# A change to a kernel

A Trainium2 kernel in raw Bass. Each change is traced through the code before it is run; then its result is given, and at the end why.

## The inputs

From the reference program:

~~~python
D_MODEL = 2048
BATCH = 1
SEQ = 512
DEPTH = 1
DEC_BATCH = 8
DEC_SEQ = 4
PAST_LEN = 4096
PAGE_SIZE = 128
HEAD_DIM = 128
N_META = 16
H_ATT = D_MODEL // 256
H_CONV = D_MODEL // 512
H_MLSTM = D_MODEL // 512
D_ATT = H_ATT * HEAD_DIM
D_CONV = H_CONV * HEAD_DIM
D_MLSTM = H_MLSTM * HEAD_DIM
D_MIX = D_ATT + D_CONV + D_MLSTM
CONV_WIDTH = 3
D_FF = 4 * D_MODEL
Q_BLOCK = 128
CHUNK = 128
D_IN = 3 * D_ATT + 3 * D_CONV + 4 * D_MLSTM + 2 * H_MLSTM
ALPHA = (2 * DEPTH) ** 0.25
BETA_INIT = (8 * DEPTH) ** -0.25
SB_SCALE = HEAD_DIM ** -0.5
SB_BIAS_INIT = -6.0
MLSTM_K_SCALE = HEAD_DIM ** -0.5
LN_EPS = 1e-5
RMS_EPS = 1e-6
kernel_name = 'hymba_sb_conv_mlstm_step'
_drawn_inputs = setup_inputs
def setup_inputs(seed: int = 0) -> dict:
    key = jax.random.key(seed)
    ks = jax.random.split(key, 23)
    f32 = jnp.float32
    n_pages = PAST_LEN // PAGE_SIZE
    n_phys = (DEC_BATCH * n_pages * 5) // 4
    def nrm(k, shape, scale=1.0):
        return jax.random.normal(k, shape, f32) * scale
    page_table = jax.random.permutation(ks[4], n_phys)[: DEC_BATCH * n_pages]
    page_table = page_table.reshape(DEC_BATCH, n_pages).astype(jnp.int32)
    return {
        'x_prompt': nrm(ks[0], (BATCH, SEQ, D_MODEL)),
        'x_sample': nrm(ks[1], (DEC_BATCH, DEC_SEQ, D_MODEL)),
        'cache_k': nrm(ks[2], (DEPTH, n_phys, PAGE_SIZE, H_ATT, HEAD_DIM)),
        'cache_v': nrm(ks[3], (DEPTH, n_phys, PAGE_SIZE, H_ATT, HEAD_DIM)),
        'page_table': page_table,
        'state_conv': nrm(ks[5], (DEPTH, DEC_BATCH, CONV_WIDTH - 1, D_CONV)),
        'state_C': nrm(ks[6], (DEPTH, DEC_BATCH, H_MLSTM, HEAD_DIM, HEAD_DIM), 0.1),
        'state_n': nrm(ks[7], (DEPTH, DEC_BATCH, H_MLSTM, HEAD_DIM), 0.1),
        'state_m': nrm(ks[8], (DEPTH, DEC_BATCH, H_MLSTM)),
        'meta_tokens': nrm(ks[9], (N_META, D_MODEL)),
        'w_in': nrm(ks[10], (DEPTH, D_MODEL, D_IN), D_MODEL ** -0.5),
        'sb_bias': SB_BIAS_INIT + nrm(ks[22], (DEPTH, H_ATT), 0.1),
        'conv_w': nrm(ks[11], (DEPTH, CONV_WIDTH, D_CONV), CONV_WIDTH ** -0.5),
        'b_i': nrm(ks[12], (DEPTH, H_MLSTM), 0.1),
        'b_f': 3.0 + nrm(ks[13], (DEPTH, H_MLSTM), 0.5),
        'g_mix': 1.0 + nrm(ks[14], (DEPTH, D_MIX), 0.05),
        'w_out': nrm(ks[15], (DEPTH, D_MIX, D_MODEL), BETA_INIT * D_MIX ** -0.5),
        'ln1_g': 1.0 + nrm(ks[16], (DEPTH, D_MODEL), 0.05),
        'ln1_b': nrm(ks[17], (DEPTH, D_MODEL), 0.02),
        'w_up': nrm(ks[18], (DEPTH, D_MODEL, D_FF), D_MODEL ** -0.5),
        'w_down': nrm(ks[19], (DEPTH, D_FF, D_MODEL), BETA_INIT * D_FF ** -0.5),
        'ln2_g': 1.0 + nrm(ks[20], (DEPTH, D_MODEL), 0.05),
        'ln2_b': nrm(ks[21], (DEPTH, D_MODEL), 0.02),
    }
def setup_inputs(seed=0):
    import zlib
    import numpy as np
    out = dict(_drawn_inputs(seed))
    spreads = {}
    factors = {'ln1_b': 2.687, 'ln2_b': 2.772}
    for name, (base, spread) in spreads.items():
        noise = np.random.default_rng([zlib.crc32(name.encode()), seed]).standard_normal(out[name].shape)
        drawn = base * np.exp(spread * noise) if base else spread * noise
        out[name] = __import__('jax').numpy.asarray(drawn.astype(out[name].dtype))
    for name, factor in factors.items():
        out[name] = (out[name] * factor).astype(out[name].dtype)
    return out
~~~

## The kernel

This version passes the check below. Parts that the changes do not touch are left out, as marked.

~~~python
import math
from contextlib import ExitStack
import concourse.bass as bass
from concourse import mybir
F32 = mybir.dt.float32
F32R = mybir.dt.float32r
I32 = mybir.dt.int32
ALU = mybir.AluOpType
ACT = mybir.ActivationFunctionType
P = 128
D = 2048
KT = D // P
KH = KT // 2
# ... lines 14 to 21 left out
TM = T - NMETA
# ... lines 23 to 103 left out
def phase_project(nc, dram, keep):
# ... lines 105 to 107 left out
    RAW, WH, STAGE = 3, 3, 3
    XT = 4 * NTT
    with ExitStack() as ctx:
# ... lines 111 to 151 left out
        raw_full = [sem(f"raw_full{i}") for i in range(RAW)]
        stored = [sem(f"stored{i}") for i in range(STAGE)]
# ... lines 154 to 169 left out
        def is_stored(eng, u):
            eng.wait_ge(stored[place(u) % STAGE], 16 * (place(u) // STAGE + 1))
        w_in = dram["w_in"][0].rearrange("(k p) n -> p k n", p=P)
        def load_w(eng, n):
# ... lines 174 to 179 left out
            else:
                p, part = pair_and_part(n)
                src = w_in[:, CK * part:CK * part + CK, 2 * P * p:2 * P * (p + 1)]
                out = raw[n % RAW][:, :, :]
            eng.dma_start(out, src).then_inc(raw_full[n % RAW], 16)
        @block.sync
        def _(sp):
# ... lines 187 to 259 left out
            for i in range(STAGE):
                sp.wait_ge(stored[i], 16 * len(range(i, NUNIT, STAGE)))
        @block.gpsimd
        def _(po):
            G_ = nc.gpsimd
            G_.memset(ident[:, :], 0.0).then_inc(consts, 1)
# ... lines 266 to 279 left out
            G_.tensor_scalar(page_of_row[:, :], page_of_row[:, :], 32.0, None, ALU.mult).then_inc(consts, 1)
            po.wait_ge(consts, 4)
            G_.tensor_tensor(key_rows[:, :], page_of_row[:, :], lane[:, :], ALU.add).then_inc(consts, 1)
            po.wait_ge(consts, 5)
            with nc.allow_non_contiguous_dma("128 words"):
                bias = dram["sb_bias"]
                for j in range(NJ):
                    for w in range(4):
                        for g in range(2):
                            row = 32 * j + 8 * w + NQ * g
                            po.dma_start(brow[row:row + NQ, :], bass.AP(bias.tensor, bias.offset + 2 * j + g, [[0, NQ], [1, 1]]))\
                                .then_inc(small_in, 16)
# ... lines 292 to 303 left out
            G_.memset(mask_tail, 1.0).then_inc(consts, 1)
            G_.memset(mask_lt, 1.0).then_inc(consts, 1)
# ... lines 306 to 312 left out
            G_.memset(mask_tail[0:NMETA, 512:TP], 1.0).then_inc(consts, 1)
# ... lines 314 to 321 left out
        def _(pe):
# ... lines 323 to 349 left out
            def chunk(n):
# ... lines 351 to 356 left out
                else:
                    p, part = pair_and_part(n)
# ... lines 359 to 434 left out
        def _(ac):
            A = nc.scalar.activation
            def high(n):
                ac.wait_ge(raw_full[n % RAW], 16 * (n // RAW + 1))
                if n >= WH:
                    ac.wait_ge(chunk_done, n - WH + 1)
                A(wh[n % WH][:, :, :], raw[n % RAW][:, :, :], ACT.Copy).then_inc(hi_done, 1)
# ... lines 442 to 451 left out
            def evac(u):
# ... lines 453 to 461 left out
                if n >= STAGE:
                    ac.wait_ge(stored[n % STAGE], 16 * (n // STAGE))
# ... lines 464 to 469 left out
            def store(u):
                n = place(u)
                ac.wait_ge(evac_done, n + 1)
                ac.dma_start(dram["prj_scratch"][u], stage[n % STAGE][:, :]).then_inc(stored[n % STAGE], 16)
# ... lines 474 to 486 left out
            def probabilities(b, half):
                ac.wait_ge(qk_done, NSTEP * b + 4 * half + 4)
                if b == 0 and half == 0:
                    ac.wait_ge(small_in, 16 * 8 * NJ)
# ... lines 491 to 544 left out
        def _(dv):
# ... lines 546 to 550 left out
            def low(n):
                dv.wait_ge(hi_done, n + 1)
                V.tensor_tensor(wl[n % WH][:, :, :], raw[n % RAW][:, :, :], wh[n % WH][:, :, :].bitcast(F32),
                                ALU.subtract).then_inc(lo_done, 1)
            low(0)
            for n in range(XT):
# ... lines 557 to 559 left out
                V.tensor_tensor(xl[:, 4 * g:4 * g + 4, t0:t0 + r], BANKS[n % 8][:, 0:4 * r].rearrange("p (k r) -> p k r", k=4),
                                xh[:, 4 * g:4 * g + 4, t0:t0 + r].bitcast(F32), ALU.subtract).then_inc(xl_done, 1)
# ... lines 562 to 645 left out
def phase_mix(nc, dram, keep, rest):
# ... lines 647 to 649 left out
    with ExitStack() as ctx:
# ... lines 651 to 740 left out
        def _(sp):
# ... lines 742 to 770 left out
            rows = dram["gate_scratch"]
            for m in range(HM):
                sp.dma_start(m_row[:, m, :], every_partition(rows[m, 0:T], T)).then_inc(rows_in, 16)
                sp.dma_start(sbc[:, m, :], every_partition(rows[m, T:T + NS], NS)).then_inc(rows_in, 16)
# ... lines 775 to 1125 left out
        def _(dv):
# ... lines 1127 to 1250 left out
            dv.wait_ge(small_in, 16 * (1 + HC))
# ... lines 1252 to 1278 left out
            V.tensor_tensor(rs_lo[:, :], rs, rs_hi[:, :].bitcast(F32), ALU.subtract).then_inc(rs_done, 1)
# ... lines 1280 to 1288 left out
        def _(po):
            G_ = nc.gpsimd
# ... lines 1291 to 1304 left out
            G_.memset(ones[:, :], 1.0).then_inc(consts, 1)
            with nc.allow_non_contiguous_dma("a few hundred words"):
                po.dma_start(g_mix[:, :], dram["g_mix"][0].rearrange("(k p) -> p k", p=P)).then_inc(small_in, 16)
                for c in range(HC):
                    po.dma_start(convw[:, c, :], dram["conv_w"][0, :, c * P:(c + 1) * P].rearrange("j p -> p j"))\
                        .then_inc(small_in, 16)
            G_.memset(eps[:, :], RMS_EPS).then_inc(consts, 1)
            G_.memset(pick[:, :], 0.0).then_inc(consts, 1)
            po.wait_ge(consts, 4)
            G_.memset(pick[:, 31:32], 1.0).then_inc(consts, 1)
# ... lines 1315 to 1352 left out
def phase_out(nc, dram, keep, big):
# ... lines 1354 to 1356 left out
    with ExitStack() as ctx:
# ... lines 1358 to 1384 left out
        raw_full = [sem(f"raw_full{i}") for i in range(2)]
# ... lines 1386 to 1395 left out
        def _(sp):
            w_out = dram["w_out"][0].rearrange("(k p) n -> p k n", p=P)
            w_up = dram["w_up"][0].rearrange("(k p) n -> p k n", p=P)
            def load_w(n):
                src, u = (w_out, n % KT) if n < NPASS else (w_up, n - NPASS)
                for i, ks in enumerate(HALF_K):
                    sp.wait_ge(lo_done, 2 * (n - 2) + i + 1)
                    sp.dma_start(raw[n % 2][:, ks, :], src[:, ks, u * P:(u + 1) * P]).then_inc(raw_full[n % 2], 16)
            def load_x(j):
                c, u = divmod(j, KT)
                if j >= 2:
                    sp.wait_ge(y_done, j - 1)
# ... lines 1408 to 1410 left out
            for i in range(2):
                sp.sem_inc(raw_full[i], 32)
                load_x(i)
            load_w(2)
            with nc.allow_non_contiguous_dma("three vectors of the width"):
                for n, name in enumerate(("ln1_g", "ln1_b")):
                    sp.dma_start(vecs[:, n, :], dram[name][0].rearrange("(k p) -> p k", p=P)).then_inc(small_in, 16)
# ... lines 1418 to 1421 left out
            for i in range(2):
                sp.wait_ge(raw_full[i], 32 * (KT + 2))
        @block.gpsimd
        def _(po):
            G_ = nc.gpsimd
            G_.memset(eps[:, 1:2], LN_EPS).then_inc(consts, 1)
            for c, cols in enumerate(HALVES):
                for n in range(KT - 1):
                    po.wait_ge(y_done, KT * c + n + 1)
# ... lines 1431 to 1439 left out
        def _(pe):
# ... lines 1441 to 1445 left out
            def unit(j):
                c = j // KT
                pe.wait_ge(lo_done, 2 * (j + 1))
                if j >= 2:
                    pe.wait_ge(y_done, j - 1)
# ... lines 1451 to 1466 left out
            def mean(c):
# ... lines 1468 to 1470 left out
                pe.wait_ge(y_done, KT * (c + 1))
# ... lines 1472 to 1512 left out
        def _(ac):
            A = nc.scalar.activation
            def split_part(n, i):
                if i == 0:
                    ac.wait_ge(raw_full[n % 2], 32 * (n // 2 + 1))
# ... lines 1518 to 1520 left out
            def split(n):
                for i in range(2):
                    split_part(n, i)
            def high(h, c):
                A(cell(xh, h, c), hT[:, h, HALVES[c]], ACT.Copy).then_inc(hh_done, 1)
# ... lines 1526 to 1549 left out
            for j in range(NPASS - 1):
# ... lines 1551 to 1565 left out
                if j == KT + 1:
                    deviation(0)
                    ac.wait_ge(small_in, 32)
# ... lines 1569 to 1579 left out
            ac.wait_ge(raw_full[0], 32 * (KT + 2))
# ... lines 1581 to 1583 left out
        def _(dv):
# ... lines 1585 to 1590 left out
            def split(n):
                for i in range(2):
                    split_part(n, i)
            def low(n, k, c):
                dv.wait_ge(hh_done, n + 1)
                V.tensor_tensor(cell(xl, k, c), hT[:, k, HALVES[c]], cell(xh, k, c).bitcast(F32), ALU.subtract).then_inc(hl_done, 1)
            def residual(j):
# ... lines 1598 to 1602 left out
                V.scalar_tensor_tensor(out, xr[j % 2][:, 1, :], ALPHA, out, ALU.mult, ALU.add).then_inc(y_done, 1)
            def from_centre(n, c):
# ... lines 1605 to 1607 left out
                dv.wait_ge(y_done, KT * c + n + 1)
# ... lines 1609 to 1616 left out
            def off_centre(c):
                off, mean = centre[:, HALVES[c]], shift[:, HALVES[c]]
                dv.wait_ge(shift_done, 2 * c + 2)
                V.tensor_tensor(off, mean, off, ALU.subtract).then_inc(stat_done, 1)
# ... lines 1621 to 1643 left out
            for j in range(NPASS - 1):
                c, u = divmod(j, KT)
                residual(j)
                if j == 0:
                    dv.wait_ge(stat_done, 1)
                    dv.wait_ge(sd1_done, 1)
                    V.tensor_tensor(root_lo[:, :], rs[:, HALVES[1]], root_hi[:, :].bitcast(F32), ALU.subtract).then_inc(stat_done, 1)
# ... lines 1651 to 1696 left out
            V.tensor_tensor(ring_l[0], raw[0][:, HALF_K[0], :], ring_h[0].bitcast(F32), ALU.subtract).then_inc(lo_done, 1)
# ... lines 1698 to 1702 left out
def phase_ff(nc, dram, keep, big):
# ... lines 1704 to 1707 left out
    UP, DOWN = 7, 4
    FIRST = 2 * DOWN
    BY_FREE = (0, 2, 1, 3)
# ... lines 1711 to 1714 left out
    W = HALF_M
    Q = [raw[i // 2][:, KH * (i % 2):KH * (i % 2) + KH, :] for i in range(4)]
    all_raw = keep["raw"][:, :, :, :].rearrange("p a k n -> p (a k n)")
    with ExitStack() as ctx:
# ... lines 1719 to 1722 left out
        B11, T1, B21, B22, T2, T3, T4 = range(7)
        WHOLE = {}
        PRODUCTS = ((0, B11), (3, T4), (1, B21), (3, T2), (0, T1), (2, T3), (1, B22))
        BANK_OF = (0, 3, 1, 0, 2, 0, 2)
        OPENS = (0, 1, 2, 4)
        NT, WIDE = 4, 512
        def over(name, shape, at, dt=F32):
            return nc.alloc_sbuf_tensor_at("ff_" + name, shape, dt, offset=at)
        for x in (T1, T2, T3, T4):
            WHOLE[x] = over(f"whole{x}", [P, KH, W], region + (COMBO_AT[x] + 1) * COMBO)[:, :, :]
        NARROW, GAP = CH * P, (KH - CH) * P
        left_over = [over(f"left_over{i}", [P, 3, KH * P], keep["raw_at"] + 4 * (4 * KH * P - GAP + 3 * KH * P * i))[:, :, 0:GAP] for i in range(2)]
# ... lines 1735 to 1738 left out
        SUMS = ("T1", "T3", "T2", "T4")
        COMBOS = 7
        PLACE = (6, 3, 4, 2, 0, 1, 5)
        made = [base[:, KT * T - 4 * W:KT * T + 4 * W], over("made1", [P, 8 * W], U_AT)[:, :]]
        split = [[base[:, (2 * i + j) * COMBOS * W:(2 * i + j + 1) * COMBOS * W] for j in range(2)] for i in range(2)]
# ... lines 1744 to 1750 left out
        gain_s, offset_s, rows, out_s = (over(f"sample{i}", [P, WIDE], spare_at + 8 * D + 4 * i * WIDE)[:, :] for i in range(4))
# ... lines 1752 to 1757 left out
        fourth_h, fourth_l = (over(f"fourth_{i}", [P, KH, P], fourth_at + 4 * i * KH * P, F32R)[:, :, :] for i in range(2))
        X = [[G[2 * i + d // 2][:, d % 2, :] for d in range(DOWN)] for i in range(2)]
        SAMPLE = MEAN = X[1][3]
        QUARTERS = [slice(WIDE * d, WIDE * (d + 1)) for d in range(DOWN)]
# ... lines 1762 to 1764 left out
             "out 3.0", "out 3.1", "out 3.2", "out 3.3"))}
        ACT_AT = {x: n + 1 for n, x in enumerate(
            ("ident_a", "select", "rows", "sd s", "sd 0", "norm s", "sd 1", "sd 2", "sd 3"))}
        PE_AT = {"rows": 1, "mean": 2, "var": 3}
        POOL_AT = {"eps": 1, "half 0": 2, "half 1": 3, "part_sum": 4}
        raw_full = [sem(f"raw_full{i}") for i in range(4)]
        five_full = [sem(f"five_full{i}") for i in range(7)]
        spilled = [sem(f"spilled{i}") for i in range(2)]
# ... lines 1773 to 1782 stand in the diff
        FIRST_ADDS = KT
        def part(slot, kp):
            h, c = divmod(slot, 2)
            return y[:, KH * h + 2 * kp:KH * h + 2 * kp + 2, HALVES[c]]
        def pair(x, i, kp):
            return x[i][:, 2 * kp:2 * kp + 2, :]
        def first_tile(t):
            return (t + KH) % KT
        def last_raw(d):
            return flat(Q[LAST_FREE[d]]).rearrange("p (k n) -> p k n", k=FB)
        def tokens(t):
            return slice(P * t, P * (t + 1))
        def base_of(g):
            return FIRST + UP * g
        def product_at(g, n):
            return DOWN + UP * g + n + 1
# ... lines 1799 to 1805 left out
        def weights_of(g, role):
            return Q[role] if g < NUP else ROLE[role][(g - NUP) % 2]
        def weights_in(g, role):
            if g < NUP:
                return raw_full[role], 16 * (g + 2)
# ... lines 1811 to 1832 left out
        def y_adds(v):
            return FIRST_ADDS + 7 * v
        u2_end = made[half_of(LAST_BLK)][:, 4 * W:8 * W].rearrange("p (a n) -> p a n", a=FB)
        @block.sync
        def _(sp):
# ... lines 1838 to 1840 left out
            def load_up(q, b):
                sp.dma_start(Q[q], w_up[:, KH * (q % 2):KH * (q % 2) + KH, (FB * b + q // 2) * P:(FB * b + q // 2 + 1) * P])\
                    .then_inc(raw_full[q], 16)
            def load_down(q, b, t):
                sp.dma_start(flat(Q[q]).rearrange("p (k n) -> p k n", k=FB), w_down[:, FB * b:FB * (b + 1), t * P:(t + 4) * P])\
                    .then_inc(raw_full[q], 16)
            def load_role(g, role):
# ... lines 1848 to 1851 left out
                k0, cols = 1 + CH * chunk, slice((2 * p + role // 2) * P, (2 * p + role // 2 + 1) * P)
# ... lines 1853 to 1858 left out
            def spill(b):
                i = half_of(b)
                chunk, k = divmod(b - 1, CH)
                sp.wait_ge(combo_lo, b)
                for j in range(2):
                    sp.dma_start(dram["u_scratch"][chunk, j, :, :, k, :].rearrange("c p t -> p c t"),
                                 split[i][j].rearrange("p (c t) -> p c t", c=COMBOS)).then_inc(spilled[i], 16)
            def fill_window(chunk, n, j):
                at = 2 * COMBOS * chunk + 2 * n + j
                sp.dma_start(window[:, at % NSLOTS, :, :].bitcast(F32), dram["u_scratch"][chunk, j, PLACE[n]])\
                    .then_inc(win_in[n], 16)
            def refill_y(p):
                if p >= 2:
                    sp.wait_ge(y_done, y_adds(p - 2) + 1)
                sp.dma_start(y[:, 2 * p:2 * p + 2, :], dram["y_scratch"][:, 2 * p:2 * p + 2, :]).then_inc(y_in[p % 2], 16)
# ... lines 1874 to 1900 stand in the diff
            g = NUP - 1
            def fill_first(product, places):
                sp.wait_ge(up_done, product_at(g, product))
                for at in places:
                    fill_window(0, at // 2, at % 2)
            for i in range(2):
                sp.wait_ge(spilled[i], 32 * (CH // 2))
            fill_first(0, (0, 1))
# ... lines 1909 to 1918 left out
            sp.wait_ge(y_out, 16 * NSPILL)
# ... lines 1920 to 1927 left out
            sp.wait_ge(up_done, product_at(g, 6))
# ... lines 1929 to 1931 left out
            for v in range(NVISIT - 1):
# ... lines 1933 to 1940 left out
                if more and border:
                    sp.wait_ge(up_done, product_at(g, 0))
# ... lines 1943 to 1946 left out
                if more and border:
                    for n in range(early + 1, COMBOS):
                        sp.wait_ge(up_done, product_at(g, n - early))
                        for j in range(2):
                            fill_window(chunk + 1, n, j)
                elif more and 3 <= p < 3 + early:
                    if p == 3:
                        for i in range(2):
                            sp.wait_ge(spilled[i], 32 * (CH // 2) * (chunk + 2))
                        sp.wait_ge(up_done, product_at(g - 4, 6))
# ... lines 1957 to 1965 left out
                if v == NVISIT - NPAIR + 1:
                    sp.wait_ge(up_done, product_at(NGRP - NPAIR - 1, 6))
                    for out_all, out_rows, name in ((gain, gain_s, "ln2_g"), (offset, offset_s, "ln2_b")):
                        sp.dma_start(out_all, every_partition(dram[name], D)).then_inc(small_in, 16)
                        for d in range(DOWN):
                            piece = dram[name][:, QUARTERS[d]]
                            sp.dma_start(out_rows[NS * d:NS * (d + 1), :], bass.AP(piece.tensor, piece.offset, [[0, NS], [1, WIDE]]))\
                                .then_inc(small_in, 16)
# ... lines 1974 to 1979 left out
            sp.wait_ge(end_dve, DVE_AT["out s"])
            for d in range(DOWN):
                sp.dma_start(ys[:, QUARTERS[d]], out_s[NS * d:NS * (d + 1), :]).then_inc(stored, 16)
            for t in range(NT - 1):
                sp.wait_ge(end_dve, DVE_AT[f"out {t}"])
                sp.dma_start(yp[tokens(t), :], out[t]).then_inc(stored, 16)
            for d in range(DOWN):
                sp.wait_ge(end_dve, DVE_AT[f"out 3.{d}"])
                sp.dma_start(yp[tokens(3), QUARTERS[d]], out[3][:, QUARTERS[d]]).then_inc(stored, 16)
            for q in range(4):
                sp.wait_ge(raw_full[q], 16 * NBLK)
            sp.wait_ge(stored, 16 * (DOWN + NT - 1 + DOWN))
        @block.tensor
        def _(pe):
# ... lines 1994 to 1998 left out
            def up_plain():
                for n, q in enumerate(BY_FREE):
                    pe.wait_ge(lo_done, n + 1)
                    m, h = q // 2, q % 2
                    for c in range(2):
                        for k in range(KH):
                            last = third(G[2 + m][:, c, 0:HALF_M], ring_h[n % RING][:, k, :], ring_l[n % RING][:, k, :], HI[2 * h + c][:, k, :],
                                         LO[2 * h + c][:, k, :], h == 0 and k == 0, h == 1 and k == KH - 1)
                    last.then_inc(up_done, 1)
            def down_first():
                for d in range(DOWN):
                    n = DOWN + d
                    pe.wait_ge(lo_done, n + 1)
                    if d == 0:
                        pe.wait_ge(low_done, 1)
                    w_hi, w_lo = (flat(x[n % RING]).rearrange("p (k n) -> p k n", k=FB) for x in (ring_h, ring_l))
                    for i in range(4):
                        t = 4 * d + i
                        if t >= 2:
                            pe.wait_ge(y_done, t - 1)
                        else:
                            pe.wait_ge(copied, t + 1)
                        for c, cols in enumerate(HALVES):
                            for k in range(FB):
                                last = third(G[t % 2][:, c, 0:HALF_M], w_hi[:, k, i * P:(i + 1) * P], w_lo[:, k, i * P:(i + 1) * P],
                                             uh[:, k, cols], ul[:, k, cols], k == 0, k == FB - 1)
                        last.then_inc(down_ps, 1)
            def seven(g):
                banks, wide = banks_of(g), g < NUP
# ... lines 2028 to 2033 stand in the diff
                        elif g == 1:
                            pe.wait_ge(y_done, FIRST_ADDS)
                        elif g < NUP + 2:
                            pe.wait_ge(added, 3 * (g - 1))
                            pe.wait_ge(copied, 4 + 4 * (g - 1))
                        else:
                            pe.wait_ge(y_done, y_adds(v - 1))
                    elif wide and n in (3, 5, 6):
                        pe.wait_ge(copied, 4 + 4 * g + {3: 1, 5: 3, 6: 4}[n])
                    elif n in (3, 5, 6):
                        pe.wait_ge(y_done, y_adds(v) + {3: 1, 5: 4, 6: 5}[n])
                    if wide:
                        hi, lo, nk = HI[x], LO[x], KH
# ... lines 2047 to 2057 left out
                    last.then_inc(up_done, 1)
            def samples():
                pe.wait_ge(relu_done, NBLK)
                for d in range(DOWN):
                    pe.wait_ge(raw_full[LAST_FREE[d]], 16 * NBLK)
                pe.wait_ge(y_done, y_adds(NVISIT))
                for k in range(FB):
                    for d in range(DOWN):
                        mm(SAMPLE[NS * d:NS * (d + 1), :], u2_end[:, 1 - k, NT * P:TM], last_raw(d)[:, k, :], start=(k == 0), stop=False)
                pe.wait_ge(end_act, ACT_AT["ident_a"])
                for j in range(4):
                    for d in range(DOWN):
                        last = mm(SAMPLE[NS * d:NS * (d + 1), j * P:(j + 1) * P], y[:, 4 * d + j, NT * P:TM], ident_a, start=False, stop=(j == 3))
                last.then_inc(sample_ps, 1)
            def over_quarters(n, column):
                mm(MEAN[:, n:n + 1], select, column, start=True, stop=True).then_inc(sample_ps, 1)
            def down_last(base):
                samples()
                pe.wait_ge(combo_lo, LAST_BLK)
                slots = [(ring_h[(base + d) % RING], ring_l[(base + d) % RING]) for d in range(RING)] + [(fourth_h, fourth_l)]
                for t in range(NT):
                    if t >= 2:
                        pe.wait_ge(end_dve, DVE_AT[f"centre {t - 2}"])
                    for d in range(DOWN):
                        if t == 0:
                            pe.wait_ge(lo_done, base + d + 1)
                        if t == 1 and d == 3:
                            pe.wait_ge(end_dve, DVE_AT["scale s"])
# ... lines 2086 to 2091 left out
                        for j in range(4):
                            last = mm(bank[:, j * P:(j + 1) * P], y[:, 4 * d + j, tokens(t)], ident_a, start=False, stop=(j == 3))
                        last.then_inc(down_ps, 1)
                        if t == 0 and d == 2:
                            pe.wait_ge(end_act, ACT_AT["rows"])
                            pe.wait_ge(end_dve, DVE_AT["moments s"])
                            over_quarters(0, mv_s[:, 0:1])
                        if t == 1 and d == 0:
                            pe.wait_ge(end_dve, DVE_AT["square s"])
# ... lines 2101 to 2107 stand in the diff
        @block.scalar
        def _(ac):
            A = nc.scalar.activation
            def high(n, src, wide=True):
                if n >= FIRST + RING:
                    ac.wait_ge(up_done, n - FIRST - RING + DOWN + 1)
                elif n >= DOWN + RING:
                    ac.wait_ge(down_ps, 4 * (n - DOWN - RING + 1))
                elif n >= RING:
                    ac.wait_ge(up_done, n - RING + 1)
                A(ring(ring_h, n, wide), src, ACT.Copy).then_inc(hi_done, 1)
            def take(m, out):
                A(two(out), G[m][:, :, 0:HALF_M], ACT.Copy).then_inc(copied, 1)
            def turn_high(x, kp, made, times):
                ac.wait_ge(made, times)
                A(pair(HI, x, kp), pair(WHOLE, x, kp), ACT.Copy).then_inc(turned, 1)
            for m in range(2):
                take(m, u2[:, m, :])
            ac.sem_inc(hi_done, 1)
            for n in range(1, 3):
                high(n, Q[BY_FREE[n]])
# ... lines 2129 to 2137 stand in the diff
                high(n, Q[BY_FREE[n % 4]])
            ac.wait_ge(up_done, DOWN)
# ... lines 2140 to 2147 stand in the diff
                if n in (0, 1, 2):
                    ac.wait_ge(*weights_in(g, PRODUCTS[n][0]))
                else:
                    ac.wait_ge(sum_done, sums_of(g) + {3: 2, 4: 3, 5: 1, 6: 4}[n])
                high(base_of(g) + n, weights_of(g, PRODUCTS[n][0]), g < NUP)
            def copy(out, bank, g, n):
                ac.wait_ge(up_done, product_at(g, n))
                A(out, bank, ACT.Copy).then_inc(copied, 1)
            def next_high(g, n):
                if g + 1 < NGRP:
                    high_of(g + 1, n)
                else:
                    ac.wait_ge(raw_full[LAST_FREE[n]], 16 * NBLK)
                    ac.wait_ge(lo_done, base_of(NGRP - 1) + 7)
                    high(base_of(NGRP) + n, Q[LAST_FREE[n]])
            def square(b):
                ac.wait_ge(added, 3 * (b - 1))
                A(whole_u(b), whole_u(b), ACT.Relu).then_inc(positive, 1)
                ac.wait_ge(positive, b - 1)
                A(whole_u(b), whole_u(b), ACT.Square).then_inc(relu_done, 1)
            def combos_high(b):
                i = half_of(b)
                ac.wait_ge(sums_made, 4 * b)
                if b <= 2:
                    ac.wait_ge(y_out, 16 * NSPILL)
# ... lines 2173 to 2180 stand in the diff
                if b > 2:
                    ac.wait_ge(combo_lo, b - 2)
                copy(block_u(b, 0, 0), banks[0], g, 0)
                high_of(g, 4)
                if g > 0:
                    square(b - 1)
                high_of(g, 5)
                copy(block_u(b, 1, 0), banks[3], g, 1)
                copy(block_u(b, 0, 1), banks[0], g, 3)
                high_of(g, 6)
# ... lines 2191 to 2195 left out
            for v in range(NVISIT):
                g = NUP + v
                for n in (3, 4):
                    high_of(g, n)
                if v == 0:
                    square(LAST_BLK)
                if v == NVISIT - NPAIR + 1:
                    ac.wait_ge(up_done, product_at(NGRP - NPAIR - 1, 6))
                    A(uh_end, u2_end, ACT.Copy).then_inc(combo_hi, 1)
                for n in (5, 6):
                    high_of(g, n)
                for n in range(3):
                    next_high(g, n)
            ac.wait_ge(raw_full[LAST_FREE[3]], 16 * NBLK)
            A(fourth_h, Q[LAST_FREE[3]], ACT.Copy).then_inc(hi_done, 1)
            A(ident_a, ident[:, :], ACT.Copy, scale=ALPHA).then_inc(end_act, 1)
            ac.wait_ge(end_pool, POOL_AT["part_sum"])
            some = part_sum[:, 64:96]
            A(select.rearrange("p (a n) -> p a n", a=4), bass.AP(some.tensor, some.offset, [some.ap[0], [0, 4], some.ap[1]]),
              ACT.Copy, scale=0.25).then_inc(end_act, 1)
            ac.wait_ge(sample_ps, PE_AT["rows"])
            A(rows, SAMPLE, ACT.Copy).then_inc(end_act, 1)
            def deviation(t):
                ac.wait_ge(end_dve, DVE_AT[f"moments {t}"])
                s = 4 * (t % 2)
                A(mv[:, s + 2:s + 3], mv[:, s + 1:s + 2], ACT.Sqrt, bias=eps).then_inc(end_act, 1)
            ac.wait_ge(sample_ps, PE_AT["var"])
            A(mv_s[:, 4:5], MEAN[:, 1:2], ACT.Sqrt, bias=eps).then_inc(end_act, 1)
            deviation(0)
            ac.wait_ge(end_dve, DVE_AT["scale s"])
            A(out_s, rows, ACT.Identity, scale=mv_s[:, 4:5], bias=mv_s[:, 5:6]).then_inc(end_act, 1)
            for t in range(1, NT):
                deviation(t)
        @block.vector
        def _(dv):
            V = nc.vector
            def low(n, src, wide=True):
                dv.wait_ge(hi_done, n + 1)
                V.tensor_tensor(ring(ring_l, n, wide), src, ring(ring_h, n, wide).bitcast(F32), ALU.subtract).then_inc(lo_done, 1)
            def relu_square(x):
# ... lines 2236 to 2241 stand in the diff
                V.tensor_tensor(out, in0, in1, op).then_inc(sum_done, 1)
            def accumulate(out, in1):
                V.tensor_tensor(out, out, in1, ALU.add).then_inc(added, 1)
            def make(x, in0, in1, op, kp):
                V.tensor_tensor(pair(WHOLE, x, kp), in0, in1, op).then_inc(made_here, 1)
# ... lines 2247 to 2252 stand in the diff
                low(base_of(g) + n, weights_of(g, PRODUCTS[n][0]), g < NUP)
            def next_low(g, n):
                if g + 1 < NGRP:
                    low_of(g + 1, n)
                else:
                    low(base_of(NGRP) + n, Q[LAST_FREE[n]])
            def second_sum(g):
                if g < NGRP:
                    dv.wait_ge(*weights_in(g, 2))
                    combine(weights_of(g, 2), weights_of(g, 0), weights_of(g, 2), ALU.subtract)
            def third_sum(g):
                dv.wait_ge(sum_done, sums_of(g) + 1)
                dv.wait_ge(lo_done, base_of(g) + 2)
                combine(weights_of(g, 3), weights_of(g, 3), weights_of(g, 2), ALU.subtract)
            def first_sum(g):
                dv.wait_ge(sum_done, sums_of(g) + 2)
                combine(weights_of(g, 0), weights_of(g, 0), weights_of(g, 3), ALU.add)
            def fourth_sum(g):
                combine(weights_of(g, 1), weights_of(g, 1), weights_of(g, 3), ALU.subtract)
            dv.sem_inc(lo_done, 1)
            dv.wait_ge(copied, 2)
            relu_square(u2)
            low(1, Q[BY_FREE[1]])
# ... lines 2276 to 2308 stand in the diff
                accumulate(block_u(block_of(g), 0, 1), banks_of(g)[2])
            second_sum(0)
            for g in range(NUP):
                b, banks = block_of(g), banks_of(g)
                third_sum(g)
                if g > 0:
                    last_add(g - 1)
                low_of(g, 2)
                low_of(g, 3)
                first_sum(g)
                fourth_sum(g)
                low_of(g, 4)
                dv.wait_ge(up_done, product_at(g, 2))
                dv.wait_ge(copied, 4 + 4 * g + 1)
                accumulate(block_u(b, 0, 0), banks[1])
                low_of(g, 5)
                low_of(g, 6)
                next_low(g, 0)
                dv.wait_ge(combo_hi, b - 1)
                V.tensor_tensor(split[half_of(b - 1)][1].bitcast(F32R), combos(b - 1), split[half_of(b - 1)][0], ALU.subtract).then_inc(combo_lo, 1)
                dv.wait_ge(up_done, product_at(g, 5))
# ... lines 2330 to 2334 left out
            def to_y(out, src):
                V.scalar_tensor_tensor(out, src, 1.0 / ALPHA, out, ALU.mult, ALU.add).then_inc(y_done, 1)
            def last_to_y(g):
                v = g - NUP
                dv.wait_ge(up_done, product_at(g, 6))
                dv.wait_ge(y_done, y_adds(v) + 4)
                to_y(y[:, 2 * (v % NPAIR), HALVES[1]], banks_of(g)[2])
            for v in range(NVISIT):
# ... lines 2343 to 2348 left out
                low_of(g, 2)
                if v < NPAIR:
                    dv.wait_ge(y_in[p % 2], 16 * (p // 2 + 1))
                dv.wait_ge(up_done, product_at(g, 0))
                to_y(y[:, left, HALVES[0]], banks[0])
                low_of(g, 3)
                first_sum(g)
                fourth_sum(g)
                dv.wait_ge(up_done, product_at(g, 1))
                to_y(y[:, right, HALVES[0]], banks[3])
                low_of(g, 4)
                dv.wait_ge(up_done, product_at(g, 2))
                dv.wait_ge(y_done, y_adds(v) + 1)
                to_y(y[:, left, HALVES[0]], banks[1])
                low_of(g, 5)
                dv.wait_ge(up_done, product_at(g, 3))
                to_y(y[:, left, HALVES[1]], banks[0])
                low_of(g, 6)
                dv.wait_ge(up_done, product_at(g, 4))
                to_y(y[:, right, HALVES[1]], banks[2])
                if v == NVISIT - NPAIR + 1:
                    dv.wait_ge(combo_hi, LAST_BLK)
                    V.tensor_tensor(ul_end, u2_end, uh_end.bitcast(F32), ALU.subtract).then_inc(combo_lo, 1)
                next_low(g, 0)
                second_sum(g + 1)
                dv.wait_ge(up_done, product_at(g, 5))
                dv.wait_ge(y_done, y_adds(v) + 5)
# ... lines 2376 to 2381 left out
            V.tensor_tensor(fourth_l, Q[LAST_FREE[3]], fourth_h.bitcast(F32), ALU.subtract).then_inc(lo_done, 1)
            step = Chain(dv, dve)
            def statistics(t, banks):
                for d in banks:
                    dv.wait_ge(down_ps, KT + DOWN * t + d + 1)
                    ins = V.bn_stats(stats[:, d, :], X[t % 2][d])
                return ins
            def moments(t):
                s = 4 * (t % 2)
                V.bn_aggr(mv[:, s:s + 2], flat(stats[:, :, :])).then_inc(end_dve, 1)
            def centre(t):
                s = 4 * (t % 2)
                dv.wait_ge(end_dve, DVE_AT[f"moments {t}"])
                for i in range(2):
                    last = V.scalar_tensor_tensor(
                        out[t][:, 2 * WIDE * i:2 * WIDE * (i + 1)].rearrange("p (a n) -> p a n", a=2), G[2 * (t % 2) + i][:, :, :], mv[:, s:s + 1],
                        gain[:, 2 * WIDE * i:2 * WIDE * (i + 1)].rearrange("p (a n) -> p a n", a=2), ALU.subtract, ALU.mult)
                last.then_inc(end_dve, 1)
            def root(t):
                s = 4 * (t % 2)
                dv.wait_ge(end_act, ACT_AT[f"sd {t}"])
                step(V.reciprocal(mv[:, s + 2:s + 3], mv[:, s + 2:s + 3]))
            def shift(t):
                s = 4 * (t % 2)
                root(t)
                dv.wait_ge(end_dve, DVE_AT[f"centre {t}"])
                V.scalar_tensor_tensor(out[t], out[t], mv[:, s + 2:s + 3], offset, ALU.mult, ALU.add).then_inc(end_dve, 1)
            dv.wait_ge(small_in, 16 * 2 * (1 + DOWN))
            dv.wait_ge(end_act, ACT_AT["rows"])
            step(V.bn_stats(stats_s[:, 0, :], rows))
            V.bn_aggr(mv_s[:, 0:2], stats_s[:, 0, :]).then_inc(end_dve, 1)
            statistics(0, (0, 1))
            dv.wait_ge(sample_ps, PE_AT["mean"])
            dv.wait_ge(end_dve, DVE_AT["moments s"])
            step(V.tensor_tensor(mv_s[:, 2:3], mv_s[:, 0:1], MEAN[:, 0:1], ALU.subtract))
            V.scalar_tensor_tensor(mv_s[:, 3:4], mv_s[:, 2:3], mv_s[:, 2:3], mv_s[:, 1:2], ALU.mult, ALU.add).then_inc(end_dve, 1)
# ... lines 2418 to 2420 left out
            dv.wait_ge(end_act, ACT_AT["sd s"])
            step(V.reciprocal(mv_s[:, 4:5], mv_s[:, 4:5]))
            V.scalar_tensor_tensor(mv_s[:, 5:6], MEAN[:, 0:1], -1.0, mv_s[:, 4:5], ALU.mult, ALU.mult).then_inc(end_dve, 1)
            statistics(1, (0, 1))
            dv.wait_ge(end_act, ACT_AT["norm s"])
            V.tensor_tensor(out_s, out_s, gain_s, ALU.mult).then_inc(end_dve, 1)
            dv.wait_ge(end_dve, DVE_AT["gain s"])
            V.tensor_tensor(out_s, out_s, offset_s, ALU.add).then_inc(end_dve, 1)
# ... lines 2429 to 2437 left out
            dv.wait_ge(end_dve, DVE_AT["moments 3"])
            for d, cols in enumerate(QUARTERS):
                if d == 3:
                    root(3)
                V.scalar_tensor_tensor(out[3][:, cols], X[1][d], mv[:, 4:5], gain[:, cols], ALU.subtract, ALU.mult).then_inc(end_dve, 1)
            for d, cols in enumerate(QUARTERS):
                dv.wait_ge(end_dve, DVE_AT[f"centre 3.{d}"])
                V.scalar_tensor_tensor(out[3][:, cols], out[3][:, cols], mv[:, 6:7], offset[:, cols], ALU.mult, ALU.add).then_inc(end_dve, 1)
        @block.gpsimd
        def _(po):
# ... lines 2448 to 2458 stand in the diff
                    po.wait_ge(y_out, 16 * NSPILL)
                elif b > 2:
                    po.wait_ge(combo_lo, b - 2)
                made_sum(sum_of(b, "T3"), block_u(b, 1, 1), block_u(b, 0, 1), ALU.subtract)
                made_sum(sum_of(b, "T1"), block_u(b, 0, 1), block_u(b, 0, 0), ALU.subtract)
                po.wait_ge(sums_made, 4 * b - 3)
                made_sum(sum_of(b, "T2"), sum_of(b, "T3"), block_u(b, 0, 0), ALU.add)
                po.wait_ge(sums_made, 4 * b - 1)
                made_sum(sum_of(b, "T4"), block_u(b, 1, 0), sum_of(b, "T2"), ALU.subtract)
            po.wait_ge(up_done, product_at(NGRP - NPAIR - 1, 6))
            G_.memset(eps, LN_EPS).then_inc(end_pool, 1)
            for i in range(2):
                G_.tensor_tensor(part_sum[:, NS * i:NS * (i + 1)], ident[:, 2 * NS * i:2 * NS * i + NS], ident[:, 2 * NS * i + NS:2 * NS * (i + 1)],
                                 ALU.add).then_inc(end_pool, 1)
            po.wait_ge(end_pool, POOL_AT["half 1"])
            G_.tensor_tensor(part_sum[:, 2 * NS:3 * NS], part_sum[:, 0:NS], part_sum[:, NS:2 * NS], ALU.add).then_inc(end_pool, 1)
def phase_mlp(nc, dram, keep):
    with ExitStack() as ctx:
# ... lines 2477 to 2479 left out
        for n, name in (("ring_h", "wh"), ("ring_l", "wl")):
            two_slots, third = keep[name + "0"], ctx.enter_context(nc.sbuf_tensor(f"big_{name}2", [P, KH, P], F32R))
            big[n] = [two_slots[:, 0:KH, :], two_slots[:, KH:KT, :], third[:, :, :]]
        big["at"] = -(-nc.sbuf_base // 32) * 32
        for n, j in (("h", 0), ("l", 1)):
            tiles = [nc.alloc_sbuf_tensor_at(f"big_x{n}{i}", [P, KH, HALF_M], F32R, offset=big["at"] + (at + j) * COMBO)[:, :, :]
# ... lines 2486 to 2527 left out
def kernel(**inputs):
# ... lines 2529 to 2532 left out
    arrays, dram = {}, {}
# ... lines 2534 to 2536 left out
        dram[name] = nc.dram_tensor("in_" + name, a.shape, mybir.dt.from_np(a.dtype), kind="ExternalInput").ap()
    for name, shape in _OUTS:
        dram[name] = nc.dram_tensor("out_" + name, shape, F32, kind="ExternalOutput").ap()
    dram["x_scratch"] = nc.dram_tensor("x_scratch", (2, P, KT, T), F32, kind="Internal").ap()
    dram["prj_scratch"] = nc.dram_tensor("prj_scratch", (NUNIT, P, T), F32, kind="Internal").ap()
    dram["gate_scratch"] = nc.dram_tensor("gate_scratch", (HM, T + NS), F32, kind="Internal").ap()
    dram["y_scratch"] = nc.dram_tensor("y_scratch", (P, KT, TM), F32, kind="Internal").ap()
# ... lines 2544 to 2547 left out
~~~

## The check

Each version is built for the chip and then run in the instruction-level simulator with its race detector on. The run must end, and the outputs must be finite and agree with the reference within bounds. A version can fail by a data race, a semaphore race, a deadlock, NaN or inf, wrong values, a read of memory that it has not written, or a refusal by the build. The simulator fills memory that was never written with NaN and refuses most reads of bytes that still belong to an earlier tile.

## Change 1, to the kernel above

~~~diff
--- before.py
+++ after.py
@@ -1773,10 +1773,10 @@
         win_in = [sem(f"win_in{i}") for i in range(COMBOS)]
         y_in = [sem(f"y_in{i}") for i in range(2)]
         (hi_done, lo_done, up_done, sum_done, copied, added, relu_done, positive, uh_done, low_done, down_ps, y_done, turned,
-         sums_made, combo_hi, combo_lo, y_out, small_in, sample_ps, end_act, end_dve, end_pool, dve, stored, third_made, first_made,
+         sums_made, combo_hi, combo_lo, y_out, small_in, sample_ps, end_act, end_dve, end_pool, dve, stored, first_made,
          made_here) = (
             sem(x) for x in ("hi_done lo_done up_done sum_done copied added relu_done positive uh_done low_done down_ps y_done turned "
-                             "sums_made combo_hi combo_lo y_out small_in sample_ps end_act end_dve end_pool dve stored third_made first_made made_here".split()))
+                             "sums_made combo_hi combo_lo y_out small_in sample_ps end_act end_dve end_pool dve stored first_made made_here".split()))
         block = ctx.enter_context(nc.Block())
         HALVES = [slice(0, HALF_M), slice(HALF_M, TM)]
         NLOW, NSPILL = 17, 4
@@ -1874,27 +1874,22 @@
             for d in range(DOWN):
                 sp.wait_ge(lo_done, d + 1)
                 load_down(BY_FREE[d], 0, first_tile(4 * d))
+            def spill_y(i):
+                rows = slice(KT // NSPILL * i, KT // NSPILL * (i + 1))
+                sp.dma_start(dram["y_scratch"][:, rows, :], y[:, rows, :]).then_inc(y_out, 16)
             for d in range(DOWN):
                 sp.wait_ge(lo_done, DOWN + d + 1)
                 load_role(0, BY_FREE[d])
-            def spill_y(i):
-                rows = slice(KT // NSPILL * i, KT // NSPILL * (i + 1))
-                sp.dma_start(dram["y_scratch"][:, rows, :], y[:, rows, :]).then_inc(y_out, 16)
-            sp.wait_ge(y_done, FIRST_ADDS)
-            spill_y(3)
+            for i in range(NSPILL):
+                sp.wait_ge(y_done, KT // NSPILL * (i + 1))
+                spill_y(first_tile(KT // NSPILL * i) // (KT // NSPILL))
             for g in range(NUP - 1):
                 sp.wait_ge(lo_done, base_of(g) + 5)
                 load_role(g + 1, 0)
-                if g == 0:
-                    spill_y(0)
                 sp.wait_ge(sum_done, sums_of(g) + 4)
                 load_role(g + 1, 3)
-                if g == 0:
-                    spill_y(1)
                 sp.wait_ge(lo_done, base_of(g) + 6)
                 load_role(g + 1, 2)
-                if g == 0:
-                    spill_y(2)
                 sp.wait_ge(lo_done, base_of(g) + 7)
                 load_role(g + 1, 1)
                 spill(g + 1)
@@ -2028,6 +2023,10 @@
                 v = g - NUP
                 for n, (role, x) in enumerate(PRODUCTS):
                     pe.wait_ge(lo_done, base_of(g) + n + 1)
+                    if g == 0 and x == T4:
+                        pe.wait_ge(low_done, NLOW - 4)
+                    elif g == 0 and x == T1:
+                        pe.wait_ge(low_done, NLOW)
                     if n == 0:
                         if g == 0:
                             pe.wait_ge(copied, 4)
@@ -2101,7 +2100,6 @@
                             over_quarters(1, mv_s[:, 3:4])
             up_plain()
             down_first()
-            pe.wait_ge(low_done, NLOW)
             for g in range(NGRP):
                 seven(g)
             down_last(base_of(NGRP))
@@ -2129,9 +2127,9 @@
             ac.wait_ge(relu_done, 1)
             A(uh[:, :, :], u2, ACT.Copy).then_inc(uh_done, 1)
             for kp in range(4):
-                turn_high(T3, kp, third_made, kp + 1)
-                turn_high(T2, kp, made_here, 2 * kp + 1)
-                turn_high(T4, kp, made_here, 2 * kp + 2)
+                turn_high(T3, kp, made_here, 3 * kp + 1)
+                turn_high(T2, kp, made_here, 3 * kp + 2)
+                turn_high(T4, kp, made_here, 3 * kp + 3)
                 n = 3 + kp
                 if n >= 4:
                     ac.wait_ge(raw_full[BY_FREE[n % 4]], 16)
@@ -2140,8 +2138,6 @@
             ac.wait_ge(low_done, 1)
             for m in range(2):
                 take(2 + m, u2[:, 1 - m, :])
-            for kp in range(4):
-                turn_high(T1, kp, first_made, kp + 1)
             ac.wait_ge(raw_full[BY_FREE[3]], 16)
             high(7, Q[BY_FREE[3]])
             def high_of(g, n):
@@ -2173,8 +2169,11 @@
                 else:
                     ac.wait_ge(spilled[i], 32 * ((b - 1) // 2))
                 A(split[i][0].bitcast(F32R), combos(b), ACT.Copy).then_inc(combo_hi, 1)
-            for n in range(3):
-                high_of(0, n)
+            for kp in range(4):
+                if kp % 2 == 0:
+                    high_of(0, kp // 2)
+                turn_high(T1, kp, first_made, kp + 1)
+            high_of(0, 2)
             for g in range(NUP):
                 b, banks = block_of(g), banks_of(g)
                 high_of(g, 3)
@@ -2236,6 +2235,8 @@
                 V.scalar_tensor_tensor(x, x, 0.0, x, ALU.max, ALU.mult).then_inc(relu_done, 1)
             def add_first(t):
                 dv.wait_ge(down_ps, t + 1)
+                if t >= KH and t % 2 == 0:
+                    dv.wait_ge(first_made, (t - KH) // 2 + 1)
                 out = two(y[:, first_tile(t), :])
                 V.scalar_tensor_tensor(out, G[t % 2][:, :, 0:HALF_M], 1.0 / ALPHA, out, ALU.mult, ALU.add).then_inc(y_done, 1)
             def combine(out, in0, in1, op):
@@ -2247,6 +2248,8 @@
             def turn_low(x, kp, n):
                 dv.wait_ge(turned, n)
                 V.tensor_tensor(pair(LO, x, kp), pair(WHOLE, x, kp), pair(HI, x, kp).bitcast(F32), ALU.subtract).then_inc(low_done, 1)
+            def first_make(kp):
+                V.tensor_tensor(pair(WHOLE, T1, kp), part(1, kp), part(0, kp), ALU.subtract).then_inc(first_made, 1)
             def first_low(kp):
                 turn_low(T1, kp, 13 + kp)
             def low_of(g, n):
@@ -2276,33 +2279,46 @@
             dv.wait_ge(uh_done, 1)
             V.tensor_tensor(ul[:, :, :], u2, uh[:, :, :].bitcast(F32), ALU.subtract).then_inc(low_done, 1)
             low(2, Q[BY_FREE[2]])
-            for kp in range(4):
+            def make_three(kp):
                 third, second = (pair(WHOLE, x, kp) for x in (T3, T2))
-                dv.wait_ge(third_made, kp + 1)
+                make(T3, part(3, kp), part(1, kp), ALU.subtract, kp)
+                dv.wait_ge(made_here, 3 * kp + 1)
                 make(T2, third, part(0, kp), ALU.add, kp)
-                dv.wait_ge(made_here, 2 * kp + 1)
+                dv.wait_ge(made_here, 3 * kp + 2)
                 make(T4, part(2, kp), second, ALU.subtract, kp)
+            for kp in range(3):
+                make_three(kp)
                 turn_low(T3, kp, 3 * kp + 1)
-                dv.wait_ge(made_here, 2 * kp + 2)
+                dv.wait_ge(made_here, 3 * kp + 3)
                 turn_low(T2, kp, 3 * kp + 2)
                 turn_low(T4, kp, 3 * kp + 3)
                 low(3 + kp, Q[BY_FREE[(3 + kp) % 4]])
-            for t in range(3):
+            add_first(0)
+            make_three(3)
+            turn_low(T3, 3, 10)
+            add_first(1)
+            dv.wait_ge(made_here, 12)
+            turn_low(T2, 3, 11)
+            turn_low(T4, 3, 12)
+            low(6, Q[BY_FREE[2]])
+            for t in (2, 3, 4):
                 add_first(t)
-            for kp in range(4):
-                first_low(kp)
-                add_first(3 + kp)
             low(7, Q[BY_FREE[3]])
-            add_first(7)
+            for t in (5, 6):
+                add_first(t)
             dv.wait_ge(copied, 4)
             relu_square(u2)
-            add_first(8)
-            low_of(0, 0)
-            for t in (9, 10, 11, 12):
-                add_first(t)
-            low_of(0, 1)
-            for t in (13, 14, 15):
-                add_first(t)
+            add_first(7)
+            dv.wait_ge(up_done, DOWN)
+            for kp in range(4):
+                first_make(kp)
+                for t in (8 + 2 * kp, 9 + 2 * kp):
+                    add_first(t)
+                if kp > 0:
+                    first_low(kp - 1)
+                if kp % 2 == 0:
+                    low_of(0, kp // 2)
+            first_low(3)
             def last_add(g):
                 dv.wait_ge(up_done, product_at(g, 6))
                 dv.wait_ge(copied, 4 + 4 * g + 3)
@@ -2448,11 +2464,6 @@
             G_ = nc.gpsimd
             def made_sum(out, in0, in1, op):
                 G_.tensor_tensor(out, in0, in1, op).then_inc(sums_made, 1)
-            for kp in range(4):
-                G_.tensor_tensor(pair(WHOLE, T3, kp), part(3, kp), part(1, kp), ALU.subtract).then_inc(third_made, 1)
-            po.wait_ge(up_done, DOWN)
-            for kp in range(4):
-                G_.tensor_tensor(pair(WHOLE, T1, kp), part(1, kp), part(0, kp), ALU.subtract).then_inc(first_made, 1)
             for b in range(1, NUP + 1):
                 po.wait_ge(relu_done, b + 1)
                 if b == 1:
~~~

### Trace

1. Hunks in order.
 - Semaphores: `third_made` is dropped from both the tuple and the string.
 - Sync: `spill_y` moves ahead of the `load_role(0, …)` loop. Four spills now wait on `y_done` 4, 8, 12, 16; the interleaved spills at g 0 go.
 - Tensor: `low_done, NLOW` before `seven` becomes two waits inside `seven(0)`, at T4 and T1.
 - Scalar: the T3/T2/T4 turns wait on `made_here` 3kp+1..3. The T1 turns move past `high(7)`, among `high_of(0, 0..2)`.
 - Vector: it makes T3 and T1 itself, `add_first` gains a `first_made` wait, and the sequence is reordered.
 - Pool: the T3 and T1 makes go, with the `up_done, DOWN` wait.

2. Names. The tuple and the string now both end `dve … stored first_made made_here`, so the mapping stays aligned. No printed line still uses `third_made`. `part`, `pair` and `make` exist before use. T3 and T1 become `V.tensor_tensor` with two SBUF inputs on all 128 partitions, so they share a quadrant and meet the VectorE warning of the Trainium skill page "VectorE: DVE Perf Modes".

3. Counts in `made_here`. `make_three(kp)` increments T3, T2, T4 in that order, giving 3kp+1, 3kp+2, 3kp+3. Scalar waits for exactly those: kp 0 is 1, 2, 3; kp 3 is 10, 11, 12. `turned` reaches 12 there, then T1 gives 13 to 16, and `first_low` waits `13 + kp`. The counts agree.

4. Same-engine hazards in `make_three`. The VectorE page says the drain does not make a same-engine read-after-write safe, so waits are needed. T2 reads T3 after `made_here, 3 * kp + 1`. T4 reads T2 after `3 * kp + 2`. `WHOLE[x]` sits at `(COMBO_AT[x] + 1) * COMBO`, the position of the low half, so `turn_low` may write in place. T3's turn then overwrites what T2's make read; that make has finished (3kp+2 waited). T2's turn follows a wait on 3kp+3, so T4's make has finished reading; for kp 3 that is `made_here, 12`. Scalar's reads are covered by `turned`.

5. Does `add_first` overwrite y that a make still needs? `first_tile(t)` is (t+8)%16, so t 0..7 write rows 8..15 and t 8..15 write rows 0..7. `make_three(3)` reads rows 14, 15 and 6, 7. `add_first(0)` and `(1)` write rows 8 and 9, last read by `make_three(0)`, whose completion was waited as `made_here` 3. Rows 10..15 are written after `made_here` 12. Rows 2kp and 2kp+1 are read by `first_make(kp)`; t = 8+2kp waits `first_made` kp+1 and the odd t follows it. T14: (14-8)//2+1 = 4, issued just before. No row is lost.

6. T1's space. `up_plain` reads `HI[2*h+c]` and `LO[2*h+c]`, index 1 included, which is T1. Pool's old `up_done, DOWN` guarded that. Vector now has `dv.wait_ge(up_done, DOWN)` before `first_make(0)`, and Scalar has its own `up_done, DOWN` before the T1 turns. The guard moved with the write.

7. Progress of the first part, RING being 3 slots (`fourth_h` supplies the fourth). `high(3)`..`high(6)` wait `up_done` 1..4; `up_plain` needs `lo_done` up to 4, and `low(3)` comes after `make_three(0)`, whose turns need only `made_here`. `high(4)`..`(6)` wait raw loads issued at `lo_done` 1, 2, 3. `add_first(0)` waits `down_ps` 1: the tensor engine needs `lo_done` 5, given by `low(4)` at kp 1. `add_first(1)` needs `down_ps` 2, free of `y_done`. `low(6)` needs `high(6)`, after turn 12, which `make_three(3)` allows. Nothing circular.

8. Middle part. t 2, 3, 4 need `down_ps` 5; t 4 needs `lo_done` 6 (`low(5)`) and `y_done` 3. `high(7)` waits `down_ps` 4 and loads issued at `lo_done` 4; `take` waits `up_done` 4 and `low_done` 1. So `low(7)` proceeds. t 5, 6, 7 need `down_ps` 8, with t 7 at `y_done` 6. `copied` 4 comes from the takes, before `high(7)`.

9. Last part. kp 0: t 8, 9 need `lo_done` 7 and `y_done` 7, 8. `low_of(0, 0)` needs `high(8)`, which waits `down_ps` 8 and a load issued at `lo_done` 5, and comes before any T1 turn on Scalar. kp 1: `first_low(0)` needs `turned` 13, set after `first_made` 1. kp 2: t 12 needs `lo_done` 8, done. `first_low(1)` needs `turned` 14, `first_made` 2. `low_of(0, 1)` needs `high(9)` with `down_ps` 12, reached. kp 3: `first_low(2)`, then `first_low(3)` at `turned` 16 after `first_made` 4. `high(10)` waits `down_ps` 16, needing `y_done` 14. No cycle; ring slots keep their guards.

10. Is the split `low_done` wait early? The order of increments is ul 1, then twelve for T3/T2/T4 giving 13, then T1 giving 17. PRODUCTS run B11, T4, B21, T2, T1, T3, B22. T4 waits 13, which covers T2 and T3 too; T1 waits 17. B11, B21, B22 are the plain indices 0, 2, 3 that `up_plain` already read. High halves follow transitively, since each `turn_low` waited `turned`.

11. Did the old wait protect PSUM banks? Group 0 opens at `copied` 4, meaning the takes of `G[2]` and `G[3]` are done, while g 1 waits `y_done, FIRST_ADDS`, which fits group 0 lying in `G[2]`/`G[3]` away from `add_first`'s `G[0]`/`G[1]`; `banks_of` is left out. The old `low_done` 17 preceded adds 6 onward anyway, so it never ordered the later adds against group 0.

12. Spills. i = 0..3 spill groups 2, 3, 0, 1, that is rows 8-11, 12-15, 0-3, 4-7, after adds 4, 8, 12, 16. Each group matches its four finished tiles. `y_out` still totals 16·4, and Pool's b 1 sums and `combos_high` (b ≤ 2) wait for all of it. The spills are issued earlier than before, so later writers meet them sooner. Sync blocks on `y_done` 16, and Vector reaches that without `load_role(1, …)`.

13. Pool's remaining loop begins at `relu_done` 2, fed by the second `relu_square`. It has no need of the removed makes: y reads precede adds, spills and `y_out`.

14. Nothing found breaks. The riskiest access is `first_make` writing T1's low space and reading y rows just before they change; `dv.wait_ge(up_done, DOWN)` and the `first_made` wait in `add_first` close it. The forecast is a pass, with the left-out bank and address lines as the residual doubt.

Verdict before the run: it passes the check (chance of passing: 91 in 100).

### Result

The version passed the check. It also gave the right result on a Trainium2 chip.

## Why change 1 passed

A near version deadlocked:

~~~text
DeadlockException: Deadlock detected!
simulate(): machine quiescent with 53 timeline(s) still parked — deadlock:
  core 0 I-20794: parked on SemWait { wait: SyncWait { sync_type: semaphore, id: 217, ant_name: Some("ff_y_done"), wait_mode: sem_ge_imm, wait_value: Some(12), wait_reg: None }, receive_overhead_ns: 0 }
  core 0 I-22007: parked on SemWait { wait: SyncWait { sync_type: semaphore, id: 217, ant_name: Some("ff_y_done"), wait_mode: sem_ge_imm, wait_value: Some(11), wait_reg: None }, receive_overhead_ns: 29 }
~~~

From that version to this one:

~~~diff
--- before.py
+++ after.py
@@ -2141,6 +2141,4 @@
             ac.wait_ge(raw_full[BY_FREE[3]], 16)
             high(7, Q[BY_FREE[3]])
-            for kp in range(4):
-                turn_high(T1, kp, first_made, kp + 1)
             def high_of(g, n):
                 if n in (0, 1, 2):
@@ -2172,6 +2170,9 @@
                     ac.wait_ge(spilled[i], 32 * ((b - 1) // 2))
                 A(split[i][0].bitcast(F32R), combos(b), ACT.Copy).then_inc(combo_hi, 1)
-            for n in range(3):
-                high_of(0, n)
+            for kp in range(4):
+                if kp % 2 == 0:
+                    high_of(0, kp // 2)
+                turn_high(T1, kp, first_made, kp + 1)
+            high_of(0, 2)
             for g in range(NUP):
                 b, banks = block_of(g), banks_of(g)
~~~

The tightest place is the handshake between the Vector and Scalar queues at the end of `down_first`. Vector alternates. After `first_make(0)`, `add_first(8)` and `add_first(9)` it runs `low_of(0, 0)`, which waits `hi_done` 9, the increment of `high_of(0, 0)`. Only then does it reach `first_make(1)`.

The passing version interleaves Scalar the same way. `if kp % 2 == 0:` / `high_of(0, kp // 2)` stands before `turn_high(T1, kp, first_made, kp + 1)`, so `high_of(0, 0)` waits for no T1 make, and `high_of(0, 1)` follows only the turns of kp 0 and 1.

The near version put all four T1 turns before `high_of(0, 0)`. Scalar stops in the turn of kp 1 at `first_made` 2, Vector stops in `low_of(0, 0)` at `hi_done` 9, and each holds what the other needs. Adds 0 to 9 leave `y_done` at 10. The parked waits fit: 12 is likely the sync queue's third spill, `sp.wait_ge(y_done, KT // NSPILL * (i + 1))`, and 11 likely the tensor queue's `pe.wait_ge(y_done, t - 1)` at t = 12. Both are victims; the excerpt does not show the Scalar and Vector pair.

The rule comes from the code: each queue issues its waits in order, so an increment that the other queue waits for must not stand behind a wait that only the other queue's later work, behind that wait of its own, can meet.

The trace in hindsight. The forecast was right. Step 9 decided it: `high(8)` "comes before any T1 turn on Scalar", exactly the order that the near version lacked. It also places `high(9)` correctly at `down_ps` 12. Step 14 ranked T1's space and the y rows as riskiest, while the near run shows the queue order was the fragile spot; step 9 had closed it. Step 11 rested on `banks_of`, which is left out, and step 7 on an unprinted `RING`. The simulator's pass settles the bank doubt under the race detector for this build; the separate chip run gave the right result.

To carry over. When work moves so that two queues wait on each other's increments alternately, write both queues' instruction orders side by side and check that each increment is issued before any wait that its own queue can only pass later.
